# A change to a kernel

A Trainium2 kernel in Tile. Each change is traced through the code before it is run; then its result is given, and at the end why.

## The inputs

From the reference program:

~~~python
D_MODEL = 1024
BATCH = 1
SEQ = 128
DEPTH = 2
DEC_BATCH = 1
DEC_SEQ = 512
PAST_LEN = 128
GRID_W = 64
N_MIXERS = 2
N_CONV_LAYERS = (DEPTH + 1) // 2
N_SSD_LAYERS = DEPTH // 2
CONV_WIDTH = 2 * D_MODEL
CONV_K = 31
SSD_INNER = 2 * D_MODEL
SSD_HEAD_DIM = 64
SSD_HEADS = SSD_INNER // SSD_HEAD_DIM
SSD_GROUPS = 4
D_STATE = 128
SSD_CONV_K = 5
CHUNK = 128
XBC_DIM = SSD_INNER + 2 * SSD_GROUPS * D_STATE
SSD_PROJ_DIM = SSD_INNER + XBC_DIM + 2 * SSD_HEADS
EPS = 1e-6
kernel_name = 'conv_ssd_hybrid_diffusion_step'
_drawn_inputs = setup_inputs
def setup_inputs(seed: int = 0) -> dict:
    key = jax.random.key(seed)
    ks = jax.random.split(key, 32)
    f32 = jnp.float32
    nc, ns = N_CONV_LAYERS, N_SSD_LAYERS
    def nrm(k, shape, s):
        return jax.random.normal(k, shape, f32) * s
    def dt_bias(k):
        dt = jnp.exp(jax.random.uniform(k, (ns, SSD_HEADS), f32, math.log(1e-3), math.log(1e-1)))
        return dt + jnp.log(-jnp.expm1(-dt))
    state_shape = (DEC_BATCH, ns, SSD_HEADS, SSD_HEAD_DIM, D_STATE)
    return {
        'x_prompt': nrm(ks[0], (BATCH, SEQ, D_MODEL), 1.0),
        'x_sample': nrm(ks[1], (DEC_BATCH, DEC_SEQ, D_MODEL), 1.0),
        'state_fwd': nrm(ks[2], state_shape, 0.5),
        'state_bwd': nrm(ks[3], state_shape, 0.5),
        'c': nrm(ks[4], (DEC_BATCH, D_MODEL), 1.0),
        'c_ctx': nrm(ks[5], (D_MODEL,), 1.0),
        'ada_w': nrm(ks[6], (DEPTH, D_MODEL, 3 * D_MODEL), 0.5 * D_MODEL ** -0.5),
        'ada_b': nrm(ks[7], (DEPTH, 3 * D_MODEL), 0.02),
        'norm_g': 1.0 + nrm(ks[8], (DEPTH, D_MODEL), 0.1),
        'conv_w_in': nrm(ks[9], (nc, D_MODEL, 3 * CONV_WIDTH), D_MODEL ** -0.5),
        'conv_b_in': nrm(ks[10], (nc, 3 * CONV_WIDTH), 0.02),
        'conv_w_dw': nrm(ks[11], (nc, CONV_K, CONV_WIDTH), CONV_K ** -0.5),
        'conv_b_dw': nrm(ks[12], (nc, CONV_WIDTH), 0.02),
        'conv_ln_g': 1.0 + nrm(ks[13], (nc, CONV_WIDTH), 0.1),
        'conv_ln_b': nrm(ks[14], (nc, CONV_WIDTH), 0.02),
        'conv_w_out': nrm(ks[15], (nc, CONV_WIDTH, D_MODEL), CONV_WIDTH ** -0.5),
        'ssd_w_in': nrm(ks[16], (ns, D_MODEL, SSD_PROJ_DIM), D_MODEL ** -0.5),
        'ssd_w_conv': nrm(ks[17], (ns, SSD_CONV_K, XBC_DIM), SSD_CONV_K ** -0.5),
        'ssd_b_conv': nrm(ks[18], (ns, XBC_DIM), 0.02),
        'ssd_dt_bias_f': dt_bias(ks[19]),
        'ssd_dt_bias_b': dt_bias(ks[20]),
        'ssd_a_log_f': jnp.log(jax.random.uniform(ks[21], (ns, SSD_HEADS), f32, 1.0, 16.0)),
        'ssd_a_log_b': jnp.log(jax.random.uniform(ks[22], (ns, SSD_HEADS), f32, 1.0, 16.0)),
        'ssd_d': 1.0 + nrm(ks[23], (ns, SSD_HEADS), 0.1),
        'ssd_norm_g': 1.0 + nrm(ks[24], (ns, SSD_INNER), 0.1),
        'ssd_w_out': nrm(ks[25], (ns, SSD_INNER, D_MODEL), SSD_INNER ** -0.5),
        'final_norm_g': 1.0 + nrm(ks[26], (D_MODEL,), 0.1),
    }
def setup_inputs(seed=0):
    import zlib
    import numpy as np
    out = dict(_drawn_inputs(seed))
    spreads = {}
    factors = {'conv_b_in': 8.0, 'conv_b_dw': 6.715, 'conv_ln_b': 8.0, 'ssd_d': 5.682}
    for name, (base, spread) in spreads.items():
        noise = np.random.default_rng([zlib.crc32(name.encode()), seed]).standard_normal(out[name].shape)
        drawn = base * np.exp(spread * noise) if base else spread * noise
        out[name] = jnp.asarray(drawn.astype(out[name].dtype))
    for name, factor in factors.items():
        out[name] = (out[name] * factor).astype(out[name].dtype)
    return out
~~~

## The kernel

This version passes the check below.

~~~python
from contextlib import ExitStack
import concourse.bass as bass
import concourse.tile as tile
from concourse import mybir
from concourse._compat import with_exitstack
F32 = mybir.dt.float32
F32R = mybir.dt.float32r
I32 = mybir.dt.int32
AF = mybir.ActivationFunctionType
ALU = mybir.AluOpType
P = 128
NT = 640
NP = 128
HN = 320
KD = 8
EPS = 1e-6
CK = 31
NH = 32
NG = 4
PW = 642
_C = {}
_n = 0
for _name, _w in (
    ("ng0", 8), ("ng1", 8), ("fg", 8), ("b_in", 48), ("w_dw", 16 * CK), ("b_dw", 16),
    ("ln_g", 16), ("ln_b", 16), ("ada_b", 48), ("cond", 16), ("w_c", 24 * 5), ("b_c", 24),
    ("sn_g", 16), ("dtb", 1), ("alog", 1), ("sel", 2), ("eye", 128), ("d", 32),
):
    _C[_name] = (_n, _n + _w)
    _n += _w
NCST = _n
@with_exitstack
def trunk(ctx: ExitStack, tc: tile.TileContext, a: dict):
    nc = tc.nc
    PSUM = bass.MemoryType.PSUM
    gp = ctx.enter_context(tc.tile_pool(name="gp", bufs=1))
    dr = ctx.enter_context(tc.tile_pool(name="dr", bufs=1, space=bass.MemoryType.DRAM))
    V, S, G, T = nc.vector, nc.scalar, nc.gpsimd, nc.tensor
    cst = gp.tile([P, NCST], F32, name="cst")
    nc.sync.dma_start(out=cst, in_=a["cst"])
    def c(name, i=0, n=1):
        o = _C[name][0] + i
        return cst[:, o : o + n]
    eye = c("eye", 0, 128)
    ones = gp.tile([P, P], F32, name="ones")
    V.memset(ones, 1.0)
    epsb = gp.tile([P, 1], F32, name="epsb")
    V.memset(epsb, EPS)
    x = []
    for k in range(KD):
        t = gp.tile([P, NT], F32, name=f"x{k}")
        nc.sync.dma_start(out=t, in_=a["x"][:, k, :])
        x.append(t)
    def split_w(src, n, sub, pool=gp, bufs=(2, 3, 3)):
        wf = pool.tile([P, 1024], F32, tag="wf", bufs=bufs[0], name="wf")
        nc.sync.dma_start(out=wf[:, :n], in_=src)
        wh = pool.tile([P, 1024], F32R, tag="wh", bufs=bufs[1], name="wh")
        S.copy(out=wh[:, :n], in_=wf[:, :n])
        wl = pool.tile([P, 1024], F32R, tag="wl", bufs=bufs[2], name="wl")
        sub.tensor_sub(out=wl[:, :n], in0=wf[:, :n], in1=wh[:, :n].bitcast(F32))
        return wh, wl
    sc32 = gp.tile([P, KD, 2], F32, name="sc32")
    S.activation(out=sc32, in_=c("cond", 0, 16).rearrange("p (k c) -> p k c", c=2), func=AF.Silu)
    scr = gp.tile([P, KD, 4], F32R, name="scr")
    S.copy(out=scr[:, :, 0:2], in_=sc32)
    V.tensor_sub(out=scr[:, :, 2:4], in0=sc32, in1=scr[:, :, 0:2].bitcast(F32))
    mod = [gp.tile([P, 24, 2], F32, name=f"mod{l}") for l in range(2)]
    def ada_block(l, q, ptile, sub, **kw):
        ps = ptile("ada_ps")
        for kh in range(2):
            wh, wl = split_w(a["w_ada"][l, q, kh], 1024, sub, **kw)
            for k4 in range(4):
                k = kh * 4 + k4
                T.matmul(ps[0:4, 0:256], lhsT=scr[:, k, :], rhs=wh[:, k4 * 256 : k4 * 256 + 256], start=k == 0, stop=False)
                T.matmul(ps[0:4, 0:256], lhsT=scr[:, k, :], rhs=wl[:, k4 * 256 : k4 * 256 + 256], start=False, stop=k == 7)
        row = gp.tile([4, 256], F32, tag="ada_row", bufs=1, name="ada_row")
        V.tensor_copy(out=row, in_=ps[0:4, 0:256])
        ps2 = ptile("ada_ps2")
        for j in range(2):
            T.matmul(ps2[:, 2 * j : 2 * j + 2], lhsT=row[:, j * 128 : j * 128 + 128], rhs=c("sel", 0, 2)[0:4, :], start=True, stop=True)
        for j in range(2):
            V.tensor_scalar(out=mod[l][:, 2 * q + j, :], in0=ps2[:, 2 * j : 2 * j + 2], scalar1=c("ada_b", 24 * l + 2 * q + j), scalar2=None, op0=ALU.add)
    gsc = [gp.tile([P, KD, 2], F32, name=f"gsc{l}") for l in range(2)]
    def ada_scale(l, k):
        V.tensor_scalar(out=gsc[l][:, k, :], in0=mod[l][:, 8 + k, :], scalar1=1.0, scalar2=c(f"ng{l}", k), op0=ALU.add, op1=ALU.mult)
    def dense(ps, wh, wl, wcol, hi, lo, k, first, last):
        ws, wls = wh[:, wcol : wcol + 128], wl[:, wcol : wcol + 128]
        for n, (w, h) in enumerate(((ws, hi), (ws, lo), (wls, hi))):
            for b in range(2):
                T.matmul(ps[:, b, 0:HN], lhsT=w, rhs=h[:, b * HN : b * HN + HN], start=first and n == 0, stop=last and n == 2)
    EVEN = ((0, HN, 0), (HN, NT, 0))
    ODD = ((0, 384, 0), (384, NT, 128))
    def dense_all(ps, wh, wl, tiles, wofs, banks=EVEN):
        nk = len(tiles)
        for b, (t0, t1, at) in enumerate(banks):
            for k, (hi, lo) in enumerate(tiles):
                ws, wls = wh[:, wofs[k] : wofs[k] + 128], wl[:, wofs[k] : wofs[k] + 128]
                for n, (w, t) in enumerate(((ws, hi), (ws, lo), (wls, hi))):
                    T.matmul(ps[:, b, at : at + t1 - t0], lhsT=w, rhs=t[:, t0:t1], start=k == 0 and n == 0, stop=k == nk - 1 and n == 2)
    SEGS = ((0, slice(0, 64)), (1, slice(64, HN)))
    def halves(t):
        return t.rearrange("p (b n) -> p b n", b=2)
    def gated_residual(l, m, ps):
        for cd, sl in SEGS:
            xv = halves(x[m])[:, :, sl]
            V.scalar_tensor_tensor(out=xv, in0=ps[:, :, sl], scalar=mod[l][:, 16 + m, cd : cd + 1], in1=xv, op0=ALU.mult, op1=ALU.add)
    def rms_rstd(tiles, ptile, ttile):
        acc = ttile("rms_acc")
        S.activation(out=acc, in_=tiles[0], func=AF.Square)
        for k in range(1, KD):
            sq = ttile("rms_sq")
            S.activation(out=sq, in_=tiles[k], func=AF.Square)
            V.tensor_add(out=acc, in0=acc, in1=sq)
        rs = ttile("rms_rs")
        for b in range(2):
            ps = ptile("rms_ps")
            T.matmul(ps[:, 0:HN], lhsT=ones, rhs=acc[:, b * HN : b * HN + HN], start=True, stop=True)
            S.activation(out=rs[:, b * HN : b * HN + HN], in_=ps[:, 0:HN], func=AF.Sqrt, scale=1.0 / 1024, bias=epsb)
            V.reciprocal(out=rs[:, b * HN : b * HN + HN], in_=rs[:, b * HN : b * HN + HN])
        return rs
    def hbuf(name, dt=F32R):
        return gp.tile([P, NT], dt, tag="hT", bufs=16, name=name)
    def modulate(l, k, rs, ttile):
        t = ttile("modt")
        V.tensor_mul(out=t, in0=x[k], in1=rs)
        o = ttile("modo") if l else t
        for cd, sl in SEGS:
            tv = halves(t)[:, :, sl]
            ov = tv if l == 0 else halves(o[:, 0:NP] if cd == 0 else o[:, NP:NT])
            V.tensor_scalar(out=ov, in0=tv, scalar1=gsc[l][:, k, cd : cd + 1], scalar2=mod[l][:, k, cd : cd + 1], op0=ALU.mult, op1=ALU.add)
        hi, lo = hbuf("h_hi"), hbuf("h_lo")
        S.copy(out=hi, in_=o)
        V.tensor_sub(out=lo, in0=o, in1=hi.bitcast(F32))
        return hi, lo
    first = {}
    h = []
    pa_ctx = ExitStack()
    pp = pa_ctx.enter_context(tc.tile_pool(name="l0ps", bufs=1, space=PSUM))
    def pada(name):
        return pp.tile([P, 512], F32, tag="ada", bufs=1, name=name)
    def mm(name):
        return pp.tile([P, 2, 512], F32, tag="mm", bufs=2, name=name)
    with tc.tile_pool(name="sp", bufs=1) as sp:
        def stt(name):
            return sp.tile([P, NT], F32, tag="st", bufs=6, name=name)
        rs0 = rms_rstd(x, pada, stt)
        first = [(g, mm(f"u{g}_")) for g in (16, 0)]
        wfirst = []
        for q in range(4):
            kw = dict(pool=sp, bufs=(4, 3, 3))
            ada_block(0, 4 + q, pada, V, **kw)
            ada_block(0, q, pada, V, **kw)
            if q == 0:
                wfirst = [split_w(a["w_in1"][g], 1024, G) for g, _ in first]
            for k in (2 * q, 2 * q + 1):
                ada_scale(0, k)
                h.append(modulate(0, k, rs0, stt))
                for (g, ps), (wh, wl) in zip(first, wfirst):
                    dense(ps, wh, wl, k * 128, *h[k], k, k == 0, k == 7)
    with tc.tile_pool(name="l0", bufs=1) as lp:
        def cs(name, dt=F32):
            return lp.tile([P, NT], dt, tag="cs", bufs=32, name=name)
        s1 = lp.tile([P, NT], F32, name="s1")
        s2 = lp.tile([P, NT], F32, name="s2")
        def in_tile(mt):
            ps = mm(f"u{mt}_")
            wh, wl = split_w(a["w_in1"][mt], 1024, G)
            dense_all(ps, wh, wl, h, [k * 128 for k in range(KD)])
            return ps
        cv = [None] * 16
        eb = []
        for i in range(4):
            t = lp.tile([P, 2, 30], F32, name=f"eb{i}")
            G.memset(t, 0.0)
            eb.append(t)
        def gate(i, psg, psa):
            sg = lp.tile([P, NT], F32, tag="tm", bufs=2, name="sg")
            S.activation(out=halves(sg), in_=psg[:, :, 0:HN], func=AF.Sigmoid, bias=c("b_in", 16 + i))
            v = lp.tile([P, NT], F32, tag="v", bufs=4, name="v")
            V.scalar_tensor_tensor(out=halves(v), in0=psa[:, :, 0:HN], scalar=c("b_in", i), in1=halves(sg), op0=ALU.add, op1=ALU.mult)
            return i, v
        def w_dw(i, tap):
            return c("w_dw", i * CK + tap)
        def rows(t):
            return t.rearrange("p (r w) -> p r w", w=64)
        def conv(items, npool):
            order = sorted((t for t in range(CK) if t != 15), key=lambda t: -abs(t - 15))
            late, taps = order[:npool], order[npool:]
            accp = pp.tile([P, 1536], F32, tag="cva", bufs=1, name="cva")
            accs = [accp[:, n * NT : n * NT + NT] for n in range(len(items))]
            for (i, v), acc in zip(items, accs):
                S.activation(out=acc, in_=v, func=AF.Identity, scale=w_dw(i, 15), bias=c("b_dw", i))
            for tap in taps:
                d = tap - 15
                lo, hi = max(0, -d), min(64, 64 - d)
                for (i, v), acc in zip(items, accs):
                    V.scalar_tensor_tensor(out=rows(acc)[:, :, lo:hi], in0=rows(v)[:, :, lo + d : hi + d], scalar=w_dw(i, tap), in1=rows(acc)[:, :, lo:hi], op0=ALU.mult, op1=ALU.add)
            for (i, v), acc in zip(items, accs):
                out = cv[i]
                e = eb[i % 4]
                S.copy(out=e[:, 0, 14:29], in_=v[:, HN : HN + 15])
                S.copy(out=e[:, 1, 0:15], in_=v[:, 49:64])
                ea = e[:, :, :]
                win = bass.AP(tensor=ea.tensor, offset=ea.offset, ap=[list(ea.ap[0]), [30, 2], [1, 15], [1, 15]])
                wa = w_dw(i, 16)
                wv = bass.AP(tensor=wa.tensor, offset=wa.offset, ap=[list(wa.ap[0]), [-16, 2], [1, 15], [0, 15]])
                pr = lp.tile([P, 2, 15, 15], F32, tag="pr", bufs=1, name="seam")
                G.tensor_tensor(out=pr, in0=win, in1=wv, op=ALU.mult)
                for a0, a1, n in ((0, 8, 7), (0, 4, 4), (0, 2, 2), (0, 1, 1)):
                    G.tensor_add(out=pr[:, :, a0 : a0 + n, :], in0=pr[:, :, a0 : a0 + n, :], in1=pr[:, :, a1 : a1 + n, :])
                tps = []
                for tap in late:
                    d = tap - 15
                    lo, hi = max(0, -d), min(64, 64 - d)
                    tp = lp.tile([P, 10, 51], F32, tag="tp", bufs=3, name="tp")
                    S.activation(out=tp[:, :, 0 : hi - lo], in_=rows(v)[:, :, lo + d : hi + d], func=AF.Copy, scale=w_dw(i, tap))
                    tps.append((tp, lo, hi))
                S.copy(out=out, in_=acc)
                for tp, lo, hi in tps:
                    G.tensor_add(out=rows(out)[:, :, lo:hi], in0=rows(out)[:, :, lo:hi], in1=tp[:, :, 0 : hi - lo])
                oa = out[:, 49:64]
                seam = bass.AP(tensor=oa.tensor, offset=oa.offset, ap=[list(oa.ap[0]), [HN - 49, 2], [1, 15]])
                G.tensor_add(out=seam, in0=seam, in1=pr[:, :, 0, :])
        def ln_sums(i):
            out = cv[i]
            if i == 0:
                G.tensor_copy(out=s1, in_=out)
                S.activation(out=s2, in_=out, func=AF.Square)
            else:
                G.tensor_add(out=s1, in0=s1, in1=out)
                sq = lp.tile([P, NT], F32, tag="tm", bufs=2, name="sq")
                S.activation(out=sq, in_=out, func=AF.Square)
                G.tensor_add(out=s2, in0=s2, in1=sq)
        sz = [None] * 16
        def gated(i):
            if i == 0:
                psg, psa = first[0][1], first[1][1]
            else:
                psg, psa = in_tile(16 + i), in_tile(i)
            return gate(i, psg, psa)
        items = [gated(0), gated(1)]
        for p in range(8):
            nxt = [gated(2 * p + 2), gated(2 * p + 3)] if p < 7 else []
            for i in (2 * p, 2 * p + 1):
                cv[i] = cs(f"cv{i}")
            conv(items, 4 if p < 7 else 0)
            for i in (2 * p, 2 * p + 1):
                ps = in_tile(32 + i)
                sz[i] = cs(f"sz{i}")
                S.activation(out=halves(sz[i]), in_=ps[:, :, 0:HN], func=AF.Silu, bias=c("b_in", 32 + i))
            for i in (2 * p, 2 * p + 1):
                ln_sums(i)
            if p % 2:
                ada_block(0, 8 + p // 2, pada, G)
            items = nxt
        for q in range(8):
            ada_block(1, q, pada, V)
        for k in range(KD):
            ada_scale(1, k)
        mu = lp.tile([P, NT], F32, tag="tm", bufs=2, name="mu")
        rl = lp.tile([P, NT], F32, tag="tm", bufs=2, name="rl")
        for b in range(2):
            sl = slice(b * HN, b * HN + HN)
            p1 = pada("p1")
            T.matmul(p1[:, 0:HN], lhsT=ones, rhs=s1[:, sl], start=True, stop=True)
            p2 = pada("p2")
            T.matmul(p2[:, 0:HN], lhsT=ones, rhs=s2[:, sl], start=True, stop=True)
            S.mul(out=mu[:, sl], in_=p1[:, 0:HN], mul=1.0 / 2048)
            V.tensor_mul(out=rl[:, sl], in0=mu[:, sl], in1=mu[:, sl])
            V.scalar_tensor_tensor(out=rl[:, sl], in0=p2[:, 0:HN], scalar=1.0 / 2048, in1=rl[:, sl], op0=ALU.mult, op1=ALU.subtract)
            V.tensor_scalar(out=rl[:, sl], in0=rl[:, sl], scalar1=0.0, scalar2=None, op0=ALU.max)
            S.activation(out=rl[:, sl], in_=rl[:, sl], func=AF.Sqrt, bias=epsb)
            V.reciprocal(out=rl[:, sl], in_=rl[:, sl])
        yh, yl = [], []
        for i in range(16):
            t = cv[i]
            V.tensor_sub(out=t, in0=t, in1=mu)
            V.tensor_mul(out=t, in0=t, in1=rl)
            S.activation(out=t, in_=t, func=AF.Silu, scale=c("ln_g", i), bias=c("ln_b", i))
            G.tensor_mul(out=sz[i], in0=sz[i], in1=t)
            hi = hbuf("y_hi")
            S.copy(out=hi, in_=sz[i])
            lo = cs("y_lo", F32R)
            V.tensor_sub(out=lo, in0=sz[i], in1=hi.bitcast(F32))
            yh.append(hi)
            yl.append(lo)
        pa_ctx.close()
        po1 = pa_ctx.enter_context(tc.tile_pool(name="o1ps", bufs=1, space=PSUM))
        def mm(name):
            return po1.tile([P, 2, 512], F32, tag="mm", bufs=4, name=name)
        for pi, (m0, nm) in enumerate(((0, 3), (3, 3), (6, 2))):
            pss = [mm(f"o{m0 + j}_") for j in range(nm)]
            for kp in range(8):
                wh, wl = split_w(a[f"w_out1_{pi}"][kp], 2 * nm * 128, G)
                for k2 in range(2):
                    k = 2 * kp + k2
                    for j in range(nm):
                        dense(pss[j], wh, wl, (k2 * nm + j) * 128, yh[k], yl[k], k, k == 0, k == 15)
            for j in range(nm):
                m = m0 + j
                gated_residual(0, m, pss[j])
    pa_ctx.close()
    with tc.tile_pool(name="l1", bufs=1) as lp, tc.tile_pool(name="l1ps", bufs=1, space=PSUM) as pp:
        def pm(name):
            return pp.tile([P, 512], F32, tag="b", bufs=3, name=name)
        def mm(name):
            return pp.tile([P, 2, 512], F32, tag="mm", bufs=2, name=name)
        def t2k(name):
            return lp.tile([P, 656], F32, tag="t2k", bufs=3, name=name)
        def tnt(name):
            return t2k(name)[:, 0:NT]
        rs1 = rms_rstd(x, pm, tnt)
        h = [modulate(1, k, rs1, tnt) for k in range(KD)]
        if "dbg_x1" in a:
            for k in range(KD):
                nc.sync.dma_start(out=a["dbg_x1"][:, k, :], in_=x[k])
        def in_tile(name, src):
            ps = mm(name)
            wh, wl = split_w(src, 1024, V)
            dense_all(ps, wh, wl, h, [k * 128 for k in range(KD)], ODD)
            return ps
        for q in range(8, 12):
            ada_block(1, q, pm, V)
        msk = lp.tile([P, P], I32, name="msk")
        nc.sync.dma_start(out=msk, in_=a["msk"])
        R = slice(0, 64)
        cols1 = [lp.tile([P, P], F32, name=f"cols1_{ch}") for ch in range(5)]
        cols2 = [lp.tile([P, P], F32, name=f"cols2_{ch}") for ch in range(5)]
        decb = lp.tile([P, 64, 5], F32, name="decb")
        acd = dr.tile([64, NT], F32, name="acd")
        decd = dr.tile([64, 5], F32, name="decd")
        if True:
            pdt = in_tile("dt", a["w_dt"])
            def tr(name):
                if name in ("xr", "rp", "e", "q"):
                    return lp.tile([P, NT], F32, tag="yhl", bufs=4, name=name)
                return lp.tile([P, NT], F32, tag="gf", bufs=5, name=name)
            xr, rp, e, q, t, u = (tr(n) for n in ("xr", "rp", "e", "q", "t", "u"))
            xr, rp, e, q, t, u = (z[R, :] for z in (xr, rp, e, q, t, u))
            S.activation(out=xr[:, 0:NP], in_=pdt[R, 0, 0:NP], func=AF.Identity, bias=c("dtb")[R, :])
            S.activation(out=halves(xr[:, NP:NT]), in_=pdt[R, :, 128:384], func=AF.Identity, bias=c("dtb")[R, :])
            V.tensor_scalar(out=rp, in0=xr, scalar1=0.0, scalar2=None, op0=ALU.max)
            V.scalar_tensor_tensor(out=e, in0=xr, scalar=-1.0, in1=xr, op0=ALU.mult, op1=ALU.min)
            S.activation(out=e, in_=e, func=AF.Exp)
            V.tensor_scalar(out=q, in0=e, scalar1=2.0, scalar2=None, op0=ALU.add)
            V.reciprocal(out=q, in_=q)
            V.tensor_mul(out=t, in0=e, in1=q)
            V.tensor_mul(out=t, in0=t, in1=t)
            V.tensor_scalar(out=u, in0=t, scalar1=1.0 / 17, scalar2=None, op0=ALU.mult)
            for n in (15, 13, 11, 9, 7, 5, 3):
                V.scalar_tensor_tensor(out=u, in0=u, scalar=1.0 / n, in1=t, op0=ALU.add, op1=ALU.mult)
            V.tensor_scalar(out=u, in0=u, scalar1=1.0, scalar2=2.0, op0=ALU.add, op1=ALU.mult)
            V.tensor_mul(out=q, in0=q, in1=u)
            V.tensor_mul(out=e, in0=e, in1=q)
            V.tensor_add(out=e, in0=e, in1=rp)
            S.activation(out=u, in_=rp, func=AF.Exp, scale=-1.0)
            V.tensor_mul(out=u, in0=u, in1=q)
            V.tensor_add(out=u, in0=u, in1=rp)
            S.activation(out=u, in_=u, func=AF.Ln)
            V.scalar_tensor_tensor(out=u, in0=xr, scalar=0.0, in1=u, op0=ALU.min, op1=ALU.add)
            an = lp.tile([P, 1], F32, name="an")
            S.activation(out=an[R, :], in_=c("alog")[R, :], func=AF.Exp)
            V.tensor_scalar(out=q, in0=e, scalar1=an[R, :], scalar2=-1.0, op0=ALU.mult, op1=ALU.mult)
            V.memset(t, 1.0)
            t5 = t.rearrange("p (c l) -> p c l", l=128)
            V.memset(t5[0:32, :, 0:1], 0.0)
            V.memset(t5[32:64, :, 127:128], 0.0)
            ac = rp
            V.tensor_tensor_scan(out=ac[0:32, :], data0=t[0:32, :], data1=q[0:32, :], initial=0.0, op0=ALU.mult, op1=ALU.add)
            V.tensor_tensor_scan(out=ac[32:64, ::-1], data0=t[32:64, ::-1], data1=q[32:64, ::-1], initial=0.0, op0=ALU.mult, op1=ALU.add)
            nc.sync.dma_start(out=acd, in_=ac)
            stk1 = tr("stk1")
            stk2 = tr("stk2")
            V.tensor_sub(out=stk1[0:64, :], in0=ac, in1=u)
            ea = xr
            S.activation(out=ea, in_=ac, func=AF.Exp)
            V.tensor_copy(out=stk1[64:128, :], in_=ea)
            a5 = ac.rearrange("p (c l) -> p c l", l=128)
            w5 = t.rearrange("p (c l) -> p c l", l=128)
            V.tensor_sub(out=w5[0:32], in0=a5[0:32, :, 127:128].broadcast_to([32, 5, 128]), in1=a5[0:32])
            V.tensor_sub(out=w5[32:64], in0=a5[32:64, :, 0:1].broadcast_to([32, 5, 128]), in1=a5[32:64])
            S.activation(out=t, in_=t, func=AF.Exp)
            V.tensor_mul(out=stk2[0:64, :], in0=t, in1=e)
            V.tensor_copy(out=stk2[64:128, :], in_=e)
            e5 = ea.rearrange("p (c l) -> p c l", l=128)
            de = lp.tile([P, 5], F32, name="de")
            V.tensor_copy(out=de[0:32, :], in_=e5[0:32, :, 127])
            V.tensor_copy(out=de[32:64, :], in_=e5[32:64, :, 0])
            nc.sync.dma_start(out=decd, in_=de[0:64, :])
            nc.sync.dma_start(out=decb, in_=decd.unsqueeze(0).broadcast_to([P, 64, 5]))
            for ch in range(5):
                for stk, cols in ((stk1, cols1), (stk2, cols2)):
                    pt = pp.tile([P, 512], F32, tag="tr", bufs=1, name="pt")
                    T.transpose(pt[:, 0:128], stk[:, ch * 128 : ch * 128 + 128], eye)
                    S.copy(out=cols[ch], in_=pt[:, 0:128])
        up = []
        for i in range(2):
            t = lp.tile([P, 646], F32, name=f"up{i}")
            G.memset(t[:, 0:2], 0.0)
            G.memset(t[:, 130:132], 0.0)
            G.memset(t[:, 644:646], 0.0)
            up.append(t)
        nup = [0]
        def xbc(name, j, tag, bufs):
            ps = in_tile(name, a["w_xbc"][j])
            u = up[nup[0] % 2]
            nup[0] += 1
            S.copy(out=u[:, 2:130], in_=ps[:, 0, 0:NP])
            S.copy(out=halves(u[:, 132:644]), in_=ps[:, :, 128:384])
            acc = t2k("cacc")[:, 0:PW]
            S.activation(out=acc, in_=u[:, 0:PW], func=AF.Identity, scale=c("w_c", j * 5), bias=c("b_c", j))
            for d in range(1, 5):
                V.scalar_tensor_tensor(out=acc, in0=u[:, d : d + PW], scalar=c("w_c", j * 5 + d), in1=acc, op0=ALU.mult, op1=ALU.add)
            o = lp.tile([P, PW], F32, tag=tag, bufs=bufs, name=name)
            S.activation(out=o, in_=acc, func=AF.Silu)
            return o
        def cofs(ch):
            return 0 if ch == 0 else 2 + ch * 128
        D8 = lambda ap: ap.rearrange("p (h q) -> p h q", h=8)
        def bc64(cols, o):
            return cols[:, o : o + 8].unsqueeze(2).broadcast_to([P, 8, 64])
        grp = {}
        def phase_a(g):
            xt = [lp.tile([P, 512], F32, tag="xt", bufs=10, name=f"xt{g}_{ch}") for ch in range(5)]
            for j in range(4):
                xs = xbc("xs", 4 * g + j, "xs", 1)
                pt = pp.tile([P, 512], F32, tag="tr", bufs=1, name="ptx")
                for ch in range(4):
                    T.transpose(pt[:, ch * 128 : ch * 128 + 128], xs[:, cofs(ch) : cofs(ch) + 128], eye)
                for ch in range(4):
                    S.copy(out=xt[ch][:, j * 128 : j * 128 + 128], in_=pt[:, ch * 128 : ch * 128 + 128])
                pt = pp.tile([P, 512], F32, tag="tr", bufs=1, name="ptx4")
                T.transpose(pt[:, 0:128], xs[:, cofs(4) : cofs(4) + 128], eye)
                S.copy(out=xt[4][:, j * 128 : j * 128 + 128], in_=pt[:, 0:128])
                yield
            B = xbc("B", 16 + g, "bc", 2)
            Bt = lp.tile([P, 5, 128], F32, tag="Bt", bufs=1, name="Bt")
            for c0, c1 in ((0, 4), (4, 5)):
                pt = pp.tile([P, 512], F32, tag="tr", bufs=1, name="ptb")
                for ch in range(c0, c1):
                    T.transpose(pt[:, (ch - c0) * 128 : (ch - c0) * 128 + 128], B[:, cofs(ch) : cofs(ch) + 128], eye)
                S.copy(out=Bt[:, c0:c1, :], in_=pt[:, 0 : (c1 - c0) * 128].rearrange("p (c n) -> p c n", n=128))
            yield
            C = xbc("C", 20 + g, "bc", 2)
            grp[g] = (xt, B, Bt, C, None)
            yield
        def chunk_cols(t, ch):
            if ch == 0:
                return halves(t)[:, :, 0:64]
            o = HN * ((ch - 1) // 2) + 64 + 128 * ((ch - 1) % 2)
            return t[:, o : o + 128]
        last_tr = {}
        def phase_z(g):
            hold = ExitStack()
            xt, B, Bt, C, _ = grp[g]
            zs = [lp.tile([P, 512], F32, tag="zs", bufs=5, name=f"zs{g}_{ch}") for ch in range(5)]
            for hf in range(2):
                ws = [split_w(a["w_z"][2 * g + hf, kh], 1024, V) for kh in range(2)]
                for ch in range(5):
                    ps = pm("pz")
                    if g and ch == 0 and hf == 0:
                        hold.enter_context(tc.issue_after(last_tr[g - 1].ins))
                    for k in range(KD):
                        wh, wl = ws[k // 4]
                        o = (k % 4) * 256
                        for n, (st, mv) in enumerate(((h[k][0], wh), (h[k][0], wl), (h[k][1], wh))):
                            T.matmul(ps[:, 0:256], lhsT=st[:, ch * 128 : ch * 128 + 128], rhs=mv[:, o : o + 256], start=k == 0 and n == 0, stop=k == 7 and n == 2)
                    hold.close()
                    S.activation(out=zs[ch][:, hf * 256 : hf * 256 + 256], in_=ps[:, 0:256], func=AF.Silu)
                    if ch % 2:
                        yield
                yield
            grp[g] = (xt, B, Bt, C, zs)
        def phase_b(g):
            xt, B, Bt, C, _ = grp[g]
            o8 = 8 * g
            sf, sb = {}, {}
            for st, key, c0 in ((sf, "st_f", 1), (sb, "st_b", 4)):
                st[c0] = lp.tile([P, 512], F32, tag="st", bufs=7, name=f"{key}{c0}")
                nc.sync.dma_start(out=st[c0], in_=a[key][g])
            def chunk_state(ch, back):
                xw = lp.tile([P, 512], F32, tag="xw", bufs=2, name="xw")
                G.tensor_mul(out=D8(xw), in0=D8(xt[ch]), in1=bc64(cols2[ch], 32 * back + o8))
                ps = pp.tile([P, 512], F32, tag="b", bufs=3, name="pst")
                T.matmul(ps, lhsT=Bt[:, ch, :], rhs=xw, start=True, stop=True)
                return ps
            def chain(step, back):
                st = sb if back else sf
                ch = 4 - step if back else 1 + step
                nx = ch - 1 if back else ch + 1
                ps = chunk_state(ch, back)
                st[nx] = lp.tile([P, 512], F32, tag="st", bufs=7, name="stn")
                dec = decb[:, 32 * back + o8 : 32 * back + o8 + 8, ch].unsqueeze(2).broadcast_to([P, 8, 64])
                G.tensor_mul(out=D8(st[nx]), in0=D8(st[ch]), in1=dec)
                V.tensor_add(out=st[nx], in0=st[nx], in1=ps)
            def final_prompt(back):
                ps = chunk_state(0, back)
                o = lp.tile([P, 512], F32, tag="st", bufs=7, name="stp")
                S.copy(out=o, in_=ps)
                nc.sync.dma_start(out=a["o_st"][back, g], in_=o)
            ssq = lp.tile([P, 5], F32, tag="ssq", bufs=2, name="ssq")
            def chunk_y(ch):
                l0 = cofs(ch)
                gfs = []
                for hq in range(2):
                    gf = lp.tile([P, 4, 128], F32, tag="gf", bufs=5, name="gf")
                    gb = lp.tile([P, 4, 128], F32, tag="gf", bufs=5, name="gb")
                    for gt, o in ((gf, o8 + 4 * hq), (gb, 32 + o8 + 4 * hq)):
                        nc.sync.dma_start(out=gt, in_=acd[o : o + 4, ch * 128 : ch * 128 + 128].unsqueeze(0).broadcast_to([P, 4, 128]))
                        G.tensor_sub(out=gt, in0=gt, in1=cols1[ch][:, o : o + 4].unsqueeze(2).broadcast_to([P, 4, 128]))
                    V.copy_predicated(out=gf, mask=msk.unsqueeze(1).broadcast_to([P, 4, 128]), data=gb)
                    S.activation(out=gf, in_=gf, func=AF.Exp)
                    gfs.append(gf)
                pcb = pp.tile([P, 512], F32, tag="b", bufs=3, name="pcb")
                T.matmul(pcb[:, 0:128], lhsT=B[:, l0 : l0 + 128], rhs=C[:, l0 : l0 + 128], start=True, stop=True)
                for gf in gfs:
                    V.tensor_mul(out=gf, in0=gf, in1=pcb[:, 0:128].unsqueeze(1).broadcast_to([P, 4, 128]))
                cbd = lp.tile([P, 1], F32, tag="cbd", bufs=2, name="cbd")
                junk = lp.tile([P, 128], F32, tag="junk", bufs=1, name="junk")
                V.scalar_tensor_tensor(out=junk, in0=pcb[:, 0:128], scalar=1.0, in1=eye, op0=ALU.mult, op1=ALU.mult, accum_out=cbd)
                co = lp.tile([P, 8], F32, tag="co", bufs=2, name="co")
                V.scalar_tensor_tensor(out=co, in0=cols2[ch][:, 96 + o8 : 104 + o8], scalar=cbd, in1=c("d", o8, 8), op0=ALU.mult, op1=ALU.add)
                y = lp.tile([P, 512], F32, tag="y", bufs=2, name="y")
                G.tensor_mul(out=D8(y), in0=D8(xt[ch]), in1=co.unsqueeze(2).broadcast_to([P, 8, 64]))
                py = pp.tile([P, 512], F32, tag="b", bufs=3, name="py")
                for hh in range(8):
                    T.matmul(py[:, hh * 64 : hh * 64 + 64], lhsT=gfs[hh // 4][:, hh % 4, :], rhs=xt[ch][:, hh * 64 : hh * 64 + 64], start=True, stop=True)
                V.tensor_add(out=y, in0=y, in1=py)
                if ch:
                    for st, o in ((sf, 64 + o8), (sb, 96 + o8)):
                        po = pp.tile([P, 512], F32, tag="b", bufs=3, name="po")
                        T.matmul(po, lhsT=C[:, l0 : l0 + 128], rhs=st[ch], start=True, stop=True)
                        yo = lp.tile([P, 512], F32, tag="yo", bufs=2, name="yo")
                        V.tensor_mul(out=D8(yo), in0=D8(po), in1=bc64(cols1[ch], o))
                        G.tensor_add(out=y, in0=y, in1=yo)
                zs = grp[g][4]
                V.tensor_mul(out=zs[ch], in0=zs[ch], in1=y)
                sq = lp.tile([P, 512], F32, tag="yo", bufs=2, name="ysq")
                S.activation(out=sq, in_=zs[ch], func=AF.Square, accum_out=ssq[:, ch : ch + 1])
            for s in range(3):
                chain(s, 0)
                yield
            for back in range(2):
                final_prompt(back)
            yield
            for s, ch in enumerate((4, 3, 2, 1, 0)):
                if s < 3:
                    chain(s, 1)
                chunk_y(ch)
                yield
            zs = grp[g][4]
            S.activation(out=ssq, in_=ssq, func=AF.Sqrt, scale=1.0 / 512, bias=epsb)
            V.reciprocal(out=ssq, in_=ssq)
            for ch in range(5):
                S.activation(out=zs[ch], in_=zs[ch], func=AF.Copy, scale=ssq[:, ch : ch + 1])
            yh, yl = [], []
            for j in range(4):
                gj = c("sn_g", 4 * g + j)
                if g < 3:
                    hi = lp.tile([P, NT], F32R, tag="yhl", bufs=4, name="yh")
                    lo = lp.tile([P, NT], F32R, tag="yhl", bufs=4, name="yl")
                else:
                    hi, lo = hbuf("yh"), hbuf("yl")
                for c0, c1 in ((0, 4), (4, 5)):
                    pt = pp.tile([P, 512], F32, tag="tr", bufs=1, name="pty")
                    n = (c1 - c0) * 128
                    for ch in range(c0, c1):
                        last_tr[g] = T.transpose(pt[:, (ch - c0) * 128 : (ch - c0) * 128 + 128], zs[ch][:, j * 128 : j * 128 + 128], eye)
                    for ch in range(c0, c1):
                        pv = pt[:, (ch - c0) * 128 : (ch - c0) * 128 + 128]
                        ho, lw = chunk_cols(hi, ch), chunk_cols(lo, ch)
                        if ch == 0:
                            pv = halves(pv)
                        S.activation(out=ho, in_=pv, func=AF.Copy, scale=gj)
                        V.scalar_tensor_tensor(out=lw, in0=pv, scalar=gj, in1=ho.bitcast(F32), op0=ALU.mult, op1=ALU.subtract)
                yh.append(hi)
                yl.append(lo)
                yield
            grp[g] = (yh, yl)
        def out2(g):
            yh, yl = grp[g]
            for hf in range(2):
                tiles = [(yh[2 * hf + k], yl[2 * hf + k]) for k in range(2)]
                for mq in range(2):
                    wh, wl = split_w(a["w_out2"][g, hf, mq], 1024, V)
                    for j in range(4):
                        m = 4 * mq + j
                        ps = mm("o2")
                        dense_all(ps, wh, wl, tiles, [k * 512 + j * 128 for k in range(2)])
                        gated_residual(1, m, ps)
                        if j % 2:
                            yield
        def drive(main, other, most=99):
            for _ in main:
                if most:
                    next(other, None)
                    most -= 1
        def rest(*gens):
            for g in gens:
                for _ in g:
                    pass
        bs = [phase_b(g) for g in range(NG)]
        rest(phase_a(0))
        for g in range(NG):
            drive(phase_z(g), bs[g], 4)
            if g < 3:
                drive(phase_a(g + 1), bs[g])
                rest(bs[g], out2(g))
            else:
                rest(bs[g], out2(g))
        rs2 = rms_rstd(x, pm, tnt)
        for k in range(KD):
            o = t2k("fo")[:, 0:NT]
            V.scalar_tensor_tensor(out=o, in0=x[k], scalar=c("fg", k), in1=rs2, op0=ALU.mult, op1=ALU.mult)
            nc.sync.dma_start(out=a["o_y"][:, k, :], in_=o)
def layout(inp):
    import numpy as np
    f = {k: np.asarray(v) for k, v in inp.items()}
    con = np.ascontiguousarray
    z = {}
    xa = np.concatenate([f["x_prompt"].reshape(2, 64, 1024), f["x_sample"].reshape(2, 256, 1024)], axis=1)
    z["x"] = con(xa.reshape(NT, KD, P).transpose(2, 1, 0))
    z["w_ada"] = con(f["ada_w"].reshape(2, 2, 4, P, 12, 256).transpose(0, 4, 1, 3, 2, 5)).reshape(2, 12, 2, P, 1024)
    z["w_in1"] = con(f["conv_w_in"][0].reshape(KD, P, 48, 128).transpose(2, 1, 0, 3)).reshape(48, P, 1024)
    wo = f["conv_w_out"][0].reshape(8, 2, P, 1024)
    for i, (m0, nm) in enumerate(((0, 3), (3, 3), (6, 2))):
        z[f"w_out1_{i}"] = con(wo[:, :, :, m0 * 128 : (m0 + nm) * 128].transpose(0, 2, 1, 3)).reshape(8, P, 2 * nm * 128)
    wi = f["ssd_w_in"][0]
    z["w_xbc"] = con(wi[:, 2048:5120].reshape(KD, P, 24, 128).transpose(2, 1, 0, 3)).reshape(24, P, 1024)
    z["w_z"] = con(wi[:, 0:2048].reshape(2, 4, P, 8, 256).transpose(3, 0, 2, 1, 4)).reshape(8, 2, P, 1024)
    wd = np.zeros((KD, P, 128), np.float32)
    wd[:, :, 0:64] = wi[:, 5120:5184].reshape(KD, P, 64)
    z["w_dt"] = con(wd.transpose(1, 0, 2)).reshape(P, 1024)
    z["w_out2"] = con(f["ssd_w_out"][0].reshape(4, 2, 2, P, 2, 512).transpose(0, 1, 4, 3, 2, 5)).reshape(4, 2, 2, P, 1024)
    for k, n in (("st_f", "state_fwd"), ("st_b", "state_bwd")):
        z[k] = con(f[n][0, 0].reshape(NG, 8, 64, 128).transpose(0, 3, 1, 2)).reshape(NG, P, 512)
    cs = np.zeros((P, NCST), np.float32)
    def put(name, arr):
        lo, hi = _C[name]
        cs[: arr.shape[0], lo:hi] = arr
    def cols(v):
        return v.reshape(-1, P).T
    put("ng0", cols(f["norm_g"][0]))
    put("ng1", cols(f["norm_g"][1]))
    put("fg", cols(f["final_norm_g"]))
    put("b_in", cols(f["conv_b_in"][0]))
    put("w_dw", f["conv_w_dw"][0].reshape(CK, 16, P).transpose(2, 1, 0).reshape(P, 16 * CK))
    put("b_dw", cols(f["conv_b_dw"][0]))
    put("ln_g", cols(f["conv_ln_g"][0]))
    put("ln_b", cols(f["conv_ln_b"][0]))
    put("ada_b", f["ada_b"].reshape(48, P).T)
    put("cond", np.stack([f["c_ctx"].reshape(KD, P).T, f["c"][0].reshape(KD, P).T], axis=-1).reshape(P, 16))
    put("w_c", f["ssd_w_conv"][0].reshape(5, 24, P).transpose(2, 1, 0).reshape(P, 120))
    put("b_c", cols(f["ssd_b_conv"][0]))
    put("sn_g", cols(f["ssd_norm_g"][0]))
    put("dtb", np.concatenate([f["ssd_dt_bias_f"][0], f["ssd_dt_bias_b"][0]])[:, None])
    put("alog", np.concatenate([f["ssd_a_log_f"][0], f["ssd_a_log_b"][0]])[:, None])
    sel = np.zeros((4, 2), np.float32)
    sel[0, 0] = sel[1, 1] = sel[2, 0] = sel[3, 1] = 1.0
    put("sel", sel)
    put("eye", np.eye(P, dtype=np.float32))
    put("d", np.broadcast_to(f["ssd_d"][0][None, :], (P, NH)))
    z["cst"] = cs
    z["msk"] = np.tril(np.ones((P, P), np.int32), -1)
    return z
OUTS = {"o_y": (P, KD, NT), "o_st": (2, NG, P, 512)}
def unlayout(o_y, o_st):
    import numpy as np
    y = np.ascontiguousarray(o_y.transpose(2, 1, 0)).reshape(2, HN, 1024)
    st = np.ascontiguousarray(o_st.reshape(2, NG, P, 8, 64).transpose(0, 1, 3, 4, 2)).reshape(2, 1, 1, NH, 64, 128)
    return (
        np.ascontiguousarray(y[:, :64]).reshape(1, NP, 1024),
        np.ascontiguousarray(y[:, 64:]).reshape(1, NT - NP, 1024),
        st[0],
        st[1],
    )
def kernel(**inputs):
    import concourse.bacc as bacc
    from concourse.bass_utils import run_bass_kernel_spmd
    nc = bacc.Bacc("TRN2", target_bir_lowering=False, num_devices=1)
    arrays = layout(inputs)
    aps = {}
    for n, v in arrays.items():
        aps[n] = nc.dram_tensor(n, v.shape, mybir.dt.from_np(v.dtype), kind="ExternalInput").ap()
    for n, s in OUTS.items():
        aps[n] = nc.dram_tensor(n, s, F32, kind="ExternalOutput").ap()
    with tile.TileContext(nc) as tc:
        trunk(tc, aps)
    r = run_bass_kernel_spmd(nc, [arrays], core_ids=[0])
    return unlayout(*(r.results[0][n] for n in OUTS))
~~~

## The check

Each version is built for the chip and then run in the instruction-level simulator with its race detector on. The run must end, and the outputs must be finite and agree with the reference within bounds. A version can fail by a data race, a semaphore race, a deadlock, NaN or inf, wrong values, a read of memory that it has not written, or a refusal by the build. The simulator fills memory that was never written with NaN and refuses most reads of bytes that still belong to an earlier tile. Tile gives a tile its slot at its first write; tiles of one tag take their slots in the order in which the code first writes them, while other ready work may be reordered; a deadlock over slots is found when the kernel is built. The race detector takes semaphore waits and drains, with what follows from them, as order. Queue order serves between TensorE's matmuls and transposes, except in the row-tile case below; on another engine it does not order a compute instruction's write after an earlier compute instruction's read, whatever the distance. It also counts as data races, when nothing orders them, two engines on one PSUM bank and 32-partition quadrant, reads included; two matmuls from different row tiles of one tiling mode into one bank and quadrant; and two Pool instructions in which different Q7 cores both read or both write the same 16 partitions, the cores being counted from each operand's start partition. A wait on an engine's compute instruction covers its earlier compute instructions. Most reads of SBUF or PSUM bytes last written under another tensor's name are refused, padding included.

## Change 1, to the kernel above

~~~diff
--- before.py
+++ after.py
@@ -136,19 +136,21 @@
     pa_ctx = ExitStack()
     pp = pa_ctx.enter_context(tc.tile_pool(name="l0ps", bufs=1, space=PSUM))
     def pada(name):
-        return pp.tile([P, 512], F32, tag="ada", bufs=1, name=name)
+        return pp.tile([P, 2, 512], F32, tag="mm", bufs=2, name=name)[:, 0, :]
     def mm(name):
         return pp.tile([P, 2, 512], F32, tag="mm", bufs=2, name=name)
-    with tc.tile_pool(name="sp", bufs=1) as sp:
+    with tc.tile_pool(name="sp", bufs=1) as sp, tc.tile_pool(name="sps", bufs=1, space=PSUM) as sps:
+        def pst(name):
+            return sps.tile([P, 512], F32, tag="ada", bufs=4, name=name)
         def stt(name):
             return sp.tile([P, NT], F32, tag="st", bufs=6, name=name)
-        rs0 = rms_rstd(x, pada, stt)
+        rs0 = rms_rstd(x, pst, stt)
         first = [(g, mm(f"u{g}_")) for g in (16, 0)]
         wfirst = []
         for q in range(4):
             kw = dict(pool=sp, bufs=(4, 3, 3))
-            ada_block(0, 4 + q, pada, V, **kw)
-            ada_block(0, q, pada, V, **kw)
+            ada_block(0, 4 + q, pst, V, **kw)
+            ada_block(0, q, pst, V, **kw)
             if q == 0:
                 wfirst = [split_w(a["w_in1"][g], 1024, G) for g, _ in first]
             for k in (2 * q, 2 * q + 1):
@@ -156,6 +158,7 @@
                 h.append(modulate(0, k, rs0, stt))
                 for (g, ps), (wh, wl) in zip(first, wfirst):
                     dense(ps, wh, wl, k * 128, *h[k], k, k == 0, k == 7)
+    cvp = pa_ctx.enter_context(tc.tile_pool(name="cvps", bufs=1, space=PSUM))
     with tc.tile_pool(name="l0", bufs=1) as lp:
         def cs(name, dt=F32):
             return lp.tile([P, NT], dt, tag="cs", bufs=32, name=name)
@@ -185,8 +188,7 @@
         def conv(items, npool):
             order = sorted((t for t in range(CK) if t != 15), key=lambda t: -abs(t - 15))
             late, taps = order[:npool], order[npool:]
-            accp = pp.tile([P, 1536], F32, tag="cva", bufs=1, name="cva")
-            accs = [accp[:, n * NT : n * NT + NT] for n in range(len(items))]
+            accs = [cvp.tile([P, 1024], F32, tag="cva", bufs=2, name="cva")[:, 0:NT] for _ in items]
             for (i, v), acc in zip(items, accs):
                 S.activation(out=acc, in_=v, func=AF.Identity, scale=w_dw(i, 15), bias=c("b_dw", i))
             for tap in taps:
@@ -238,20 +240,19 @@
                 psg, psa = in_tile(16 + i), in_tile(i)
             return gate(i, psg, psa)
         items = [gated(0), gated(1)]
-        for p in range(8):
-            nxt = [gated(2 * p + 2), gated(2 * p + 3)] if p < 7 else []
-            for i in (2 * p, 2 * p + 1):
-                cv[i] = cs(f"cv{i}")
-            conv(items, 4 if p < 7 else 0)
-            for i in (2 * p, 2 * p + 1):
-                ps = in_tile(32 + i)
-                sz[i] = cs(f"sz{i}")
-                S.activation(out=halves(sz[i]), in_=ps[:, :, 0:HN], func=AF.Silu, bias=c("b_in", 32 + i))
-            for i in (2 * p, 2 * p + 1):
-                ln_sums(i)
-            if p % 2:
-                ada_block(0, 8 + p // 2, pada, G)
-            items = nxt
+        for i in range(16):
+            if i < 14:
+                items.append(gated(i + 2))
+            cv[i] = cs(f"cv{i}")
+            conv([items[i]], 4 if i < 14 else 0)
+            if i % 2:
+                for j in (i - 1, i):
+                    ps = in_tile(32 + j)
+                    sz[j] = cs(f"sz{j}")
+                    S.activation(out=halves(sz[j]), in_=ps[:, :, 0:HN], func=AF.Silu, bias=c("b_in", 32 + j))
+            ln_sums(i)
+            if i % 4 == 3:
+                ada_block(0, 8 + i // 4, pada, G)
         for q in range(8):
             ada_block(1, q, pada, V)
         for k in range(KD):
~~~

### Trace

1. Hunks in diff order.
 - `pada` now returns bank 0 of a two-bank tile of tag `mm`, bufs 2, in `l0ps`.
 - A PSUM pool `sps` (tag `ada`, bufs 4, one bank each) lives beside `sp`. `rms_rstd` and eight `ada_block` calls move to it through `pst`.
 - A pool `cvps` is entered on `pa_ctx` after `sp` and `sps` close.
 - `conv` takes one `[P, 1024]` tile per item from tag `cva`, bufs 2, sliced to 640 columns.
 - The loop of 8 pairs becomes a loop of 16 single channels. `sz` work runs on odd `i`, `ln_sums` on every `i`, and `ada_block` at `i % 4 == 3`.

2. PSUM space. The old sum was 1 + 4 + 3 = 8 banks. The first phase now has `mm` at 2 x 2 = 4 banks and `sps` at 4, so 8. Then `sps` closes and `cvps` takes 2 x 4096 bytes, which is 2 x 2 banks, so 4 + 4 = 8 again. The PSUM page gives 8 banks of 2 KiB, so both phases fit exactly. `cvp` is bound only after the `with` that holds `sps` has ended, so the two never coexist. `pa_ctx.close()` drops `cvps` and `l0ps` before `o1ps` asks for 4 x 2 = 8.

3. Names. Does `pst` collide with anything? The later `name="pst"` is only a string. `pada` reads `pp` when called. `pp` is rebound by the `l1ps` block, but the last `pada` calls are `p1` and `p2`, well before it. Layer 1 uses `pm`. `mm` is rebound only after those as well.

4. First phase. `first = [(g, mm(...)) ...]` fills both `mm` slots, u16 and u0, and they stay live until `gated(0)`. Would a `pada` in this window deadlock? None is left there: `rms_rstd(x, pst, stt)` and both `ada_block` calls use `pst`. In one `ada_block`, `ada_ps` is released by the copy to `row`, and `ps2` by the two `tensor_scalar` reads. Four slots rotate without waiting on the dense groups.

5. Accumulate flags. The dense groups for u16 and u0 stay open across the ada work. A `start` in their banks would clear their bits. The ada matmuls write `sps` banks, distinct from the four `mm` banks, so nothing is cleared. Later, `pada` takes an `mm` slot only after its previous tile has been released, and its first matmul has `start=k == 0`. The two `ps2` matmuls share one bank, but each is a complete single-matmul group on its own columns. Clearing bits does not change the data of the first.

6. Shapes and unwritten bytes. `[:, 0, :]` of `[P, 2, 512]` is `[P, 512]`, and `ps[0:4, 0:256]`, `ps2[:, 2*j:2*j+2]` and `p1[:, 0:HN]` fit in it. Bank 1 of such a tile is neither written nor read. Reads match the written parts: partitions 0 to 3 and columns 0 to 255 for `ada_ps`, four columns for `ps2`, 320 for `p1` and `p2`.

7. Row tiles. `ps2` contracts over 4 partitions starting at partition 0 for both `j`, so both matmuls use the same row tile. Another row mode reaches those banks only in a different tile's lifetime, after the readers have finished. No collision follows.

8. `cva`. `S.activation(out=acc, in_=v, func=AF.Identity, ...)` writes all 640 columns before any tap, so every later read finds bytes of its own name, even where `sps` left data. Columns 0 to 511 are in one bank and 512 to 639 in the next. Each accumulator owns its two banks, so ScalarE on one never meets VectorE on the other. Within one, activation, taps and `S.copy(out=out, in_=acc)` are dependent accesses that Tile orders. The tap has one PSUM tensor input, `acc`, the other being `v` in SBUF, and it writes fp32; the PSUM page allows that.

9. Loop by hand. Initially `items` holds v0 and v1.
 - i=0: `gated(2)` appends v2, then conv of channel 0 with 4 late taps; `ln_sums(0)` initialises `s1` and `s2`.
 - i=1: v3, conv 1, then sz0 and sz1, then `ln_sums(1)`.
 - i=2: v4 needs the slot of v0 (bufs 4), whose readers are all in conv 0, earlier in the code.
 - i=7: v9, conv 7, sz6 and sz7, ada block 8 + 1 = 9.
 - i=13: v15 is appended, so `items` has 16 entries.
 - i=14, 15: nothing appended, `npool` 0, sz14 and sz15, ada block 11.
 The ada blocks are 8, 9, 10, 11, as `8 + p // 2` gave. Each `ln_sums` runs once, in the same order, after its own conv.

10. Deadlock over `mm`. The order is psg, psa, on odd `i` two sz tiles, at every fourth `i` `ada_ps` and `ada_ps2`, then the next psg. Does any release need a later `mm` tile? psg is freed by the sigmoid into `sg` and the psa read. `sg` needs a `tm` slot, held by an older `sg` or `sq`. An `sq` needs conv of an earlier channel and a Pool add, and a `tm` slot of its own, held by an older `sg` or `sq`. All edges point backward. At the end, `p1` and `p2` take two slots; `mu` and `rl` take the two `tm` slots after the last `sq`. For b=1, `p1` waits for `S.mul`, which is earlier.

11. `tp` with bufs 3 and four late taps. The fourth ScalarE write needs the first `tp` freed by a Pool add, and that add needs `S.copy(out=out, in_=acc)`, written after it. The copy depends only on the taps and a `cs` slot, not on the fourth `tp`. It is therefore ready work that may be placed ahead while the fourth waits for a slot. The first Pool adds then free slots. With one item the chain is shorter than with two. No cycle.

12. Small buffers. `eb[i % 4]`: channel 4 rewrites parts read by the Pool multiply of channel 0, and Tile tracks that write after read. `pr` has bufs 1, and its last reader is the seam add of the earlier channel. Pool operands all start at partition 0, so each core keeps its own 16 partitions.

13. `y_lo` also takes tag `cs`. All 32 slots hold `cv` and `sz`; `cv[0]` is freed by `G.tensor_mul(out=sz[0], ...)` before the first `y_lo` write, which needs `sz[0]` anyway. The order of `cs` first writes remains cv0, cv1, sz0, sz1.

14. Weighing. No fault was found. The riskiest access is the `cva` write into banks that `sps` held, closed by the full-width `S.activation(out=acc, ...)` and by `sps` having ended. Next is `pada` in tag `mm`, closed by `pst` serving the whole window in which u16 and u0 are live. The arithmetic and its order per channel are unchanged. The forecast is a pass; the remaining doubt is the scheduler's slot order.

Verdict before the run: it passes the check (chance of passing: 88 in 100).

### Result

The version passed the check.

## Why change 1 passed

A near version deadlocked:

~~~text
DeadlockException: Deadlock detected!
Tile wh_310 (needed by I-311, InstTensorCopy from kernel.py::57) is waiting for a slot of tag 'wh' (without tag= or offset=, a tile's tag is its name) of pool 'sp' (bufs=3); all of that tag's slots are held by wh_260, wh_274, wh_296.
Tile ada_ps_257 (needed by I-264, InstMatmult from kernel.py::73) is waiting for a slot of tag 'mm' of pool 'l0ps' (bufs=2); all of that tag's slots are held by u0__130, u16__129.
Tile wh_675 (needed by I-676, InstTensorCopy from kernel.py::57) is waiting for a slot of tag 'wh' (without tag= or offset=, a tile's tag is its name) of pool 'gp' (bufs=3); all of that tag's slots are held by wh_205, wh_211, wh_620.
[cut]
~~~

From that version to this one:

~~~diff
--- before.py
+++ after.py
@@ -140,14 +140,16 @@
     def mm(name):
         return pp.tile([P, 2, 512], F32, tag="mm", bufs=2, name=name)
-    with tc.tile_pool(name="sp", bufs=1) as sp:
+    with tc.tile_pool(name="sp", bufs=1) as sp, tc.tile_pool(name="sps", bufs=1, space=PSUM) as sps:
+        def pst(name):
+            return sps.tile([P, 512], F32, tag="ada", bufs=4, name=name)
         def stt(name):
             return sp.tile([P, NT], F32, tag="st", bufs=6, name=name)
-        rs0 = rms_rstd(x, pada, stt)
+        rs0 = rms_rstd(x, pst, stt)
         first = [(g, mm(f"u{g}_")) for g in (16, 0)]
         wfirst = []
         for q in range(4):
             kw = dict(pool=sp, bufs=(4, 3, 3))
-            ada_block(0, 4 + q, pada, V, **kw)
-            ada_block(0, q, pada, V, **kw)
+            ada_block(0, 4 + q, pst, V, **kw)
+            ada_block(0, q, pst, V, **kw)
             if q == 0:
                 wfirst = [split_w(a["w_in1"][g], 1024, G) for g, _ in first]
@@ -157,4 +159,5 @@
                 for (g, ps), (wh, wl) in zip(first, wfirst):
                     dense(ps, wh, wl, k * 128, *h[k], k, k == 0, k == 7)
+    cvp = pa_ctx.enter_context(tc.tile_pool(name="cvps", bufs=1, space=PSUM))
     with tc.tile_pool(name="l0", bufs=1) as lp:
         def cs(name, dt=F32):
@@ -186,5 +189,5 @@
             order = sorted((t for t in range(CK) if t != 15), key=lambda t: -abs(t - 15))
             late, taps = order[:npool], order[npool:]
-            accs = [pp.tile([P, 1024], F32, tag="cva", bufs=2, name="cva")[:, 0:NT] for _ in items]
+            accs = [cvp.tile([P, 1024], F32, tag="cva", bufs=2, name="cva")[:, 0:NT] for _ in items]
             for (i, v), acc in zip(items, accs):
                 S.activation(out=acc, in_=v, func=AF.Identity, scale=w_dw(i, 15), bias=c("b_dw", i))
~~~

The easiest place to break is the first phase. `u16_` and `u0_` take both slots of tag `mm` at their first `dense` writes, when `q` is 0. They keep them until `gate` reads them, after `k == 7`. The dense groups for `k` of 2 to 7 need `modulate`, which needs `mod` from the ada blocks of `q` 1 to 3. Any PSUM tile those blocks take must therefore come from elsewhere.

`ada_block(0, 4 + q, pst, V, **kw)` and its partner draw from `sps`, tag `ada`, bufs 4, so they never wait on `mm`.

The near version passed `pada`, tag `mm`, bufs 2, there. Its message says `ada_ps_257` waits for a slot of `mm` while `u0__130` and `u16__129` hold both; that tile is likely from `q` equal to 1. The two `wh` waits listed are likely consequences: split weights keep their slots until matmuls read them.

The PSUM page gives 8 banks. `mm` takes 4 and `sps` 4; after `sps` closes, `cvps` takes its place with 2 x 2. That is why `cva` left `l0ps`. Full-width `S.activation(out=acc, ...)` writes columns 0 to 639 before any tap reads. The deciding rule, slot at first write, is the stated rule of Tile; the message confirms the holders.

On a chip. No chip run of this version is shown, and a pass in the simulator leaves that open.

The trace in hindsight. The forecast was right. Step 4 decided it: the ada blocks use `pst` while u16 and u0 are live. Step 2's counts recheck: 1 + 4 + 3, then 4 + 4 twice.

Step 4 is false in "`first = [(g, mm(...)) ...]` fills both `mm` slots": a slot comes at the first write, in `dense` at `q` 0, not at the call.

Step 10 is false in "psg is freed by the sigmoid into `sg` and the psa read": the sigmoid alone reads psg; `V.scalar_tensor_tensor` reads psa and `sg`.

Neither alters the outcome. The pass settles step 14's doubt over slot order and bears out step 11's "No cycle" for three `tp` slots and four late taps, as built and simulated.

To carry over. When PSUM tiles move to a shared tag, check which tiles of that tag stay open from first write to last read, and whether closing them needs another tile of the same tag.
